# A change to a kernel

A Trainium2 kernel in raw Bass. Each change is traced through the code before it is run; then its result is given, and at the end why.

## The inputs

From the reference program:

~~~python
D_MODEL = 1024
BATCH = 1
SEQ = 1024
DEPTH = 1
MIX_WIDTH = D_MODEL
GLA_WIDTH = MIX_WIDTH // 2
GLA_HEADS = 4
GLA_DV = GLA_WIDTH // GLA_HEADS
GLA_DK = GLA_DV // 2
GLA_GATE_RANK = 16
GLA_GATE_NORMALIZER = 16.0
GLA_CHUNK = 64
SB_WIDTH = MIX_WIDTH - GLA_WIDTH
SB_HEAD_DIM = 64
SB_HEADS = SB_WIDTH // SB_HEAD_DIM
SB_BLOCK = 128
MEM_LEN = 256
MEM_HEADS = 4
MEM_HEAD_DIM = D_MODEL // MEM_HEADS
D_FF = -(-8 * D_MODEL // (3 * 256)) * 256
RMS_EPS = 1e-6
GLA_QK_W = GLA_HEADS * GLA_DK
GLA_V_W = GLA_HEADS * GLA_DV
IN_SIZES = (GLA_QK_W, GLA_QK_W, GLA_V_W, GLA_V_W, GLA_GATE_RANK, SB_WIDTH, SB_WIDTH, SB_WIDTH)
D_IN = sum(IN_SIZES)
kernel_name = "hybrid_gla_stickbreaking_memxattn_swiglu"
_drawn_inputs = setup_inputs
def setup_inputs(seed: int = 0) -> dict:
    key = jax.random.key(seed)
    ks = jax.random.split(key, 24)
    f32 = jnp.float32
    def w(k, shape, fan_in):
        return jax.random.normal(k, (DEPTH,) + shape, f32) * (fan_in ** -0.5)
    def gain(k, n):
        return 1.0 + 0.01 * jax.random.normal(k, (DEPTH, n), f32)
    return {
        "x": jax.random.normal(ks[0], (BATCH, SEQ, D_MODEL), f32),
        "mem": jax.random.normal(ks[1], (BATCH, MEM_LEN, D_MODEL), f32),
        "mix_norm_w": gain(ks[2], D_MODEL),
        "w_in": w(ks[3], (D_MODEL, D_IN), D_MODEL),
        "w_gk_up": w(ks[4], (GLA_GATE_RANK, GLA_QK_W), GLA_GATE_RANK),
        "b_gk": 0.1 * jax.random.normal(ks[5], (DEPTH, GLA_QK_W), f32),
        "gla_norm_w": gain(ks[6], GLA_DV),
        "sb_norm_w": gain(ks[7], SB_HEAD_DIM),
        "w_out": w(ks[8], (MIX_WIDTH, D_MODEL), MIX_WIDTH),
        "xattn_norm_w": gain(ks[9], D_MODEL),
        "mem_norm_w": gain(ks[10], D_MODEL),
        "w_mq": w(ks[11], (D_MODEL, D_MODEL), D_MODEL),
        "w_mkv": w(ks[12], (D_MODEL, 2 * D_MODEL), D_MODEL),
        "mq_norm_w": gain(ks[13], MEM_HEAD_DIM),
        "mk_norm_w": gain(ks[14], MEM_HEAD_DIM),
        "w_mo": w(ks[15], (D_MODEL, D_MODEL), D_MODEL),
        "ffn_norm_w": gain(ks[16], D_MODEL),
        "w_gate_up": w(ks[17], (D_MODEL, 2 * D_FF), D_MODEL),
        "w_down": w(ks[18], (D_FF, D_MODEL), D_FF),
    }
def setup_inputs(seed=0):
    import zlib
    import numpy as np
    out = dict(_drawn_inputs(seed))
    spreads = {}
    factors = {'mix_norm_w': 4.708,
     'b_gk': 3.433,
     'gla_norm_w': 8.0,
     'sb_norm_w': 8.0,
     'xattn_norm_w': 8.0,
     'mem_norm_w': 8.0,
     'mq_norm_w': 8.0,
     'mk_norm_w': 8.0,
     'ffn_norm_w': 8.0}
    for name, (base, spread) in spreads.items():
        noise = np.random.default_rng([zlib.crc32(name.encode()), seed]).standard_normal(out[name].shape)
        drawn = base * np.exp(spread * noise) if base else spread * noise
        out[name] = __import__('jax').numpy.asarray(drawn.astype(out[name].dtype))
    for name, factor in factors.items():
        out[name] = (out[name] * factor).astype(out[name].dtype)
    return out
~~~

## The kernel

This version passes the check below. Parts that the changes do not touch are left out, as marked.

~~~python
from contextlib import ExitStack
import concourse.bass as bass
from concourse import mybir
ACT = mybir.ActivationFunctionType
ALU = mybir.AluOpType
AX = mybir.AxisListType
F32 = mybir.dt.float32
F32R = mybir.dt.float32r
ds = bass.ds
P = 128
SEQ = 1024
D = 1024
KT = D // P
TT = SEQ // P
HALF = 512
PW = 256
MEM = 256
DFF = 2816
EPS = 1e-6
GH, GDK, GDV = 4, 64, 128
# ... lines 21 to 23 left out
NHEADS_SB = 8
MASKED = -1.0e30
LINEAR = 40.0
COL_QG, COL_KG, COL_VG, COL_GG, COL_GK, COL_QS, COL_KS, COL_VS = 0, 256, 512, 1024, 1536, 1552, 2064, 2576
# ... lines 28 to 34 stand in the diff
NCH = DFF // PW
def starts():
    at, g, a, d, w = {}, 0, 0, 0, 0
    for name, ng, na, nd, nw in PHASES:
        at[name] = (g, a, d, w)
        g, a, d, w = g + ng, a + na, d + nd, w + nw
    return at
AT = starts()
FFN_G, FFN_A, FFN_D, FFN_W = AT["ffn"]
def panel_ends():
    ends = []
    for name, ng, _, _, nw in PHASES:
        for n in range(nw):
# ... lines 48 to 53 stand in the diff
    def mark(self, ins):
        ins.then_inc(self.sem, 1)
        self.done += 1
    def settle(self):
        self.eng.wait_ge(self.sem, self.done + self.more)
# ... lines 59 to 63 left out
def build(nc, x, mem, mix_norm_w, w_in, w_gk_up, b_gk, gla_norm_w, sb_norm_w, w_out,
# ... lines 65 to 67 left out
    mem_t = mem.rearrange("b (t p) d -> p (b t) d", p=P)
# ... lines 69 to 80 left out
    assert len(panels) == FFN_W == len(PANEL_END)
    with ExitStack() as ctx:
        BASE = 16512
        def at(name, kb, shape, dt=F32):
            return nc.alloc_sbuf_tensor_at(name, shape, dt, offset=BASE + int(kb * 1024))
        def sem(name):
            return ctx.enter_context(nc.semaphore(name))
        raw = [at(f"raw{s}", 8 * s, [P, KT, PW]) for s in range(3)]
        whi = [at(f"whi{s}", 24 + 16 * s, [P, KT, PW], F32R) for s in range(3)]
        wlo = [at(f"wlo{s}", 32 + 16 * s, [P, KT, PW], F32R) for s in range(3)]
        LENT_RAW, LENT = 16, 56
        H = 72
        hhi = at("hhi", H, [P, KT, SEQ], F32R)
# ... lines 94 to 100 stand in the diff
        nones = at("nones", C + 1, [P, P])
        gmask = at("gmask", C + 1.5, [P, P])
        smask = at("smask", C + 2, [P, P])
        negm = at("negm", C + 2.5, [P, P])
# ... lines 105 to 109 left out
        rstd = at("rstd", C + 5, [P, 32])
# ... lines 111 to 114 left out
        gout = at("gout", M, [P, TT, 512])
        kx = [at(f"kx{b}", M + 16 + 4 * b, [P, 2, NSB, P]) for b in range(2)]
        bsum = at("bsum", M + 24, [P, 2, SEQ])
# ... lines 118 to 120 left out
        gtmp = at("gtmp", M + 16, [P, 2, SEQ])
        lrt = at("lrt", LENT, [16, SEQ])
        qx = [at(f"qx{b}", LENT + 3 * b, [P, 3, 2, P]) for b in range(2)]
        at_sb = at("at_sb", LENT + 6, [P, 2, 2, P])
        kdt = at("kdt", LENT + 8, [P, 2 * P])
        state = at("state", LENT + 9, [P, 2, P])
        decay = [at(f"decay{b}", LENT + 10 + 0.125 * b, [P, 2]) for b in range(2)]
        gsq = at("gsq", LENT + 10.5, [P, 512])
        qs = at("qs", M + 16, [P, 4, SEQ])
# ... lines 130 to 135 stand in the diff
        sp_ = [at(f"sp{b}", H + 20 + 4 * b, [P, SEQ]) for b in range(2)]
        later = [at(f"later{b}", H + 28 + 4 * b, [P, SEQ]) for b in range(2)]
        att = [at(f"att{b}", H + 36 + 4 * b, [P, SEQ]) for b in range(2)]
        osq = at("osq", H + 44, [P, 512])
        memx = at("memx", LENT_RAW, [P, 2, D])
        mhi = at("mhi", M + 16, [P, KT, MEM], F32R)
        mlo = at("mlo", M + 24, [P, KT, MEM], F32R)
        kraw = at("kraw", M, [P, 2, D])
        ksq = at("ksq", M + 8, [P, 8, PW])
        khat = at("khat", LENT, [P, KT, MEM])
        vmem = at("vmem", LENT + 8, [P, 2, D])
        qt = at("qt", M, [P, KT, SEQ])
        qsq = at("qsq", LENT_RAW, [P, 4, HALF])
        prob = at("prob", LENT_RAW, [P, 4, MEM])
        probt = at("probt", LENT_RAW + 4, [P, 8, P])
        fhi = at("fhi", M, [P, 2, SEQ], F32R)
        flo = at("flo", M + 8, [P, 2, SEQ], F32R)
        fgate = at("fgate", M + 16, [P, 4, HALF])
        fhid = at("fhid", M + 24, [P, 4, HALF])
        ps_all = ctx.enter_context(nc.psum_tensor("ps_all", [P, 8, HALF], F32))
        ps = [ps_all[:, b, :] for b in range(8)]
        raw_landed = [sem(f"raw_landed{s}") for s in range(3)]
        w_split = sem("w_split")
        x_landed = [sem(f"x_landed{n}") for n in range(2)]
        xr_landed = sem("xr_landed")
        small_landed = sem("small_landed")
        mem_landed = sem("mem_landed")
        out_landed = sem("out_landed")
# ... lines 164 to 170 stand in the diff
        g_kd, g_o, g_kv, g_s, g_r, g_out = (sem(n) for n in ("g_kd", "g_o", "g_kv", "g_s", "g_r", "g_out"))
        st_kq, st_z, st_a, st_l, st_sp = (sem(n) for n in ("st_kq", "st_z", "st_a", "st_l", "st_sp"))
        st_arg, st_att, st_av = (sem(n) for n in ("st_arg", "st_att", "st_av"))
        st_sq, st_ss, st_r, st_o = (sem(n) for n in ("st_sq", "st_ss", "st_r", "st_o"))
        kn_ready, q_copied, q_squared = sem("kn_ready"), sem("q_copied"), sem("q_squared")
        rq_ready = sem("rq_ready")
        c_s, c_nb, c_e, c_p, c_t, c_pt = (sem(n) for n in ("c_s", "c_nb", "c_e", "c_p", "c_t", "c_pt"))
        c_o, c_lo = sem("c_o"), sem("c_lo")
        f_hid, f_hi, f_lo = sem("f_hid"), sem("f_hi"), sem("f_lo")
        WC_MIX, WC_XA, WC_MEM, WC_FFN, WC_GLA, WC_SB, WC_MQ, WC_MK, WC_BGK = 0, 8, 16, 24, 32, 33, 34, 36, 38
        block = ctx.enter_context(nc.Block())
        @block.sync
        def _(sp):
            for hf in range(2):
                for t in range(4 * hf, 4 * hf + 4):
                    sp.dma_start(xres[:, t, :], x_t[:, t, :]).then_inc(x_landed[hf], 16)
                if hf == 0:
                    sp.wait_ge(consts_ready, 1)
                    rows = [(WC_MIX, mix_norm_w), (WC_XA, xattn_norm_w), (WC_MEM, mem_norm_w),
                            (WC_FFN, ffn_norm_w), (WC_GLA, gla_norm_w), (WC_MQ, mq_norm_w),
                            (WC_MK, mk_norm_w), (WC_BGK, b_gk)]
                    for r, w in rows:
                        n = w.shape[1] // P
                        sp.dma_start(wrows[r:r + n, :], w.rearrange("l (r c) -> (l r) c", c=P)).then_inc(small_landed, 16)
                    for j in range(2):
                        sp.dma_start(wrows[WC_SB:WC_SB + 1, 64 * j:64 * j + 64], sb_norm_w).then_inc(small_landed, 16)
                    sp.dma_start(wgu16[:, :], w_gk_up.rearrange("l r c -> (l r) c")).then_inc(small_landed, 16)
            for p, (view, col) in enumerate(panels):
                if p >= 2:
                    sp.wait_ge(w_split, p - 1)
                sp.dma_start(raw[p % 2][:], view[:, :, col:col + PW]).then_inc(raw_landed[p % 2], 16)
                if p == AT["wout"][3] + 1:
                    sp.wait_ge(st_o, NHEADS_SB)
                    for t in range(TT):
                        sp.dma_start(xres[:, t, :], x_t[:, t, :]).then_inc(xr_landed, 16)
                if p == AT["gv"][3]:
                    sp.dma_start(memx[:], mem_t).then_inc(mem_landed, 16)
            def load_gate(slot, c):
                sp.dma_start(raw[slot][:], wgu_v[:, :, ds(c * PW, PW)]).then_inc(raw_landed[slot], 16)
            def load_up(slot, c):
                sp.dma_start(raw[slot][:], wgu_v[:, :, ds(c * PW + DFF, PW)]).then_inc(raw_landed[slot], 16)
            def load_down(slot, c):
                dst = raw[slot][:].rearrange("p (k a) n -> p k (a n)", k=2)
                sp.dma_start(dst, wdn_v[:, ds(c * 2, 2), :]).then_inc(raw_landed[slot], 16)
# ... lines 215 to 221 stand in the diff
                sp.wait_ge(w_split, FFN_W + 1 + i * 3)
                load_down(0, i)
                sp.wait_ge(w_split, FFN_W + 2 + i * 3)
                load_up(1, i + 1)
            sp.wait_ge(w_split, FFN_W + 3 * (NCH - 1))
            load_down(2, NCH - 1)
            for t in range(TT):
                sp.wait_ge(dve_freed, FFN_D + (NCH - 1) * 16 + 2 * t + 2)
                sp.dma_start(out_t[:, t, :], xres[:, t, :]).then_inc(out_landed, 16)
            sp.wait_ge(out_landed, 16 * TT)
        @block.gpsimd
        def _(pool):
            st = Steps(pool, pool_step)
            for t, v in ((ident, 0.0), (tri, -1.0), (nones, -1.0), (gmask, 1.0), (smask, 1.0), (negm, MASKED), (ones1, 1.0)):
# ... lines 236 to 238 left out
            def tri_select(t, op, base, mult, step, fill):
                return pool.affine_select(out=t[:], in_=t[:], compare_op=op, fill=fill, base=base,
                                          pattern=[[step, P]], channel_multiplier=mult)
            st.mark(tri_select(ident, ALU.not_equal, 0, 1, -1, 1.0))
            st.mark(tri_select(tri, ALU.is_ge, 0, 1, -1, 0.0))
            st.mark(tri_select(gmask, ALU.is_ge, 0, -1, 1, 0.0))
            st.mark(tri_select(smask, ALU.is_gt, 0, -1, 1, 0.0))
            tri_select(negm, ALU.is_ge, 0, 1, -1, 0.0).then_inc(consts_ready, 1)
            def split(slot):
# ... lines 248 to 260 stand in the diff
            split(0)
            pool.wait_ge(raw_landed[1], n1 + 16)
            split(1)
            pool.wait_ge(c_lo, TT)
            with pool.Fori(0, NCH - 1) as i:
                st.enter(i, 6)
                pool.wait_ge(raw_landed[2], i * 16 + 16)
                pool.wait_ge(pe_groups, FFN_G - 12 + i * 24)
                split(2)
                pool.wait_ge(raw_landed[0], i * 16 + n0 + 32)
                pool.wait_ge(pe_groups, FFN_G + 4 + i * 24)
                split(0)
                pool.wait_ge(raw_landed[1], i * 16 + n1 + 32)
                pool.wait_ge(pe_groups, FFN_G + 8 + i * 24)
                split(1)
                st.leave(NCH - 1)
            pool.wait_ge(raw_landed[2], 16 * NCH)
            pool.wait_ge(pe_groups, FFN_G + 8 + (NCH - 2) * 24 + 4)
            split(2)
        @block.tensor
        def _(pe):
            def phase(name):
                _, a, d, _ = AT[name]
                if a:
# ... lines 285 to 301 stand in the diff
                pe.matmul(dst, s_lo, m_hi, start=False, stop=False)
                return pe.matmul(dst, s_hi, m_lo, start=False, stop=last)
            def feature_panel(slot, bank0, tiles=2, wait_free=None):
                for j in range(tiles):
                    for hf in range(2):
                        g = 2 * j + hf
                        if wait_free is not None:
                            wait_free(g)
                        c = slice(hf * HALF, (hf + 1) * HALF)
                        for k in range(KT):
                            ins = three(ps[bank0 + g], whi[slot][:, k, j * P:(j + 1) * P], wlo[slot][:, k, j * P:(j + 1) * P],
                                        hhi[:, k, c], hlo[:, k, c], k == 0, k == KT - 1)
                        ins.then_inc(pe_groups, 1)
            def token_panel(slot, bank0, a_hi, a_lo, tiles, wait_free=None):
                for t in range(tiles):
                    if wait_free is not None:
                        wait_free(t)
                    for k in range(KT):
                        ins = three(ps[bank0 + t][:, 0:PW], a_hi[:, k, t * P:(t + 1) * P], a_lo[:, k, t * P:(t + 1) * P],
                                    whi[slot][:, k, :], wlo[slot][:, k, :], k == 0, k == KT - 1)
                    ins.then_inc(pe_groups, 1)
            def feature_phase(name):
# ... lines 324 to 326 left out
                with pe.Fori(0, n // 2) as i:
                    for j in range(2):
                        pe.wait_ge(w_split, i * 2 + w0 + j + 1)
                        feature_panel((w0 + j) % 2, 4 * j, wait_free=lambda g: pe.wait_ge(act_freed, i * 8 + a0 + 4 * j + g - 7))
            def token_phase(name, freed, f0):
                w0 = AT[name][3]
                n = [nw for nm, _, _, _, nw in PHASES if nm == name][0]
                phase(name)
                with pe.Fori(0, n // 2) as i:
                    for j in range(2):
                        pe.wait_ge(w_split, i * 2 + w0 + j + 1)
                        token_panel((w0 + j) % 2, 0, hhi, hlo, TT,
                                    wait_free=lambda t: pe.wait_ge(freed, i * 16 + f0 + 8 * j + t - 7))
            pe.wait_ge(consts_ready, 1)
            pe.wait_ge(small_landed, 16 * 11)
            pe.transpose(ps[7][:, 0:40], wrows[:], ident[0:40, 0:40]).then_inc(wcols_turned, 1)
# ... lines 343 to 351 left out
            for pr in range(2):
                for hf in range(2):
                    pe.matmul(ps[2 * pr + hf], wgu16[:, pr * P:(pr + 1) * P], lrt[:, hf * HALF:(hf + 1) * HALF],
                              start=True, stop=True).then_inc(pe_groups, 1)
# ... lines 356 to 369 left out
            def gla_outputs(c, b):
                pe.wait_ge(g_at, c + 1)
                pe.wait_ge(g_s, c + 1)
                for h in range(GH):
                    pr, r = h // 2, h % 2
                    dst = ps[5 + r][:, pr * GDV:(pr + 1) * GDV]
# ... lines 376 to 440 left out
                    if m >= 1:
                        values(m - 1)
                values(15)
# ... lines 444 to 456 stand in the diff
                for j in range(2):
                    pe.wait_ge(w_split, i * 2 + w0 + j + 1)
                    token_panel((w0 + j) % 2, 2 * j, mhi, mlo, 2, wait_free=lambda t: pe.wait_ge(act_freed, i * 4 + a0 + 2 * j + t - 3))
            phase("kt")
            pe.wait_ge(kn_ready, 1)
            for q in range(4):
                for k in range(2):
                    for n in range(2):
                        c = 2 * q + k
# ... lines 466 to 472 stand in the diff
                for j in range(2):
                    pe.wait_ge(w_split, i * 2 + w0 + j + 1)
                    feature_panel((w0 + j) % 2, 0, wait_free=lambda g: pe.wait_ge(act_freed, i * 8 + a0 + 4 * j + g - 3))
                    pe.wait_ge(q_squared, i * 8 + 4 * j + 4)
                    pe.wait_ge(dve_freed, i * 2 + d0 + j)
# ... lines 478 to 481 left out
                    ins.then_inc(pe_groups, 1)
            phase("xatt")
            def mscores(t):
                if t >= 2:
                    pe.wait_ge(c_e, t - 1)
                b = 2 * (t % 2)
                for h in range(4):
                    for f in range(2):
# ... lines 490 to 499 stand in the diff
                for h in range(4):
                    for n in range(2):
# ... lines 502 to 507 stand in the diff
                for k in range(KT):
                    for n in range(2):
# ... lines 510 to 519 stand in the diff
                dn_lo = wlo[slot][:].rearrange("p (k a) n -> p k (a n)", k=2)
                for t in range(TT):
                    for cc in range(2):
                        g = 2 * t + cc
                        wait_free(g)
                        for k in range(2):
                            tk = slice(t * P, (t + 1) * P)
                            cs = slice(cc * HALF, (cc + 1) * HALF)
                            ins = three(ps[(4 + g) % 8], fhi[:, k, tk], flo[:, k, tk], dn_hi[:, k, cs], dn_lo[:, k, cs],
                                        k == 0, k == 1)
                        ins.then_inc(pe_groups, 1)
# ... lines 531 to 534 left out
            with pe.Fori(0, NCH - 1) as i:
                pe.wait_ge(w_split, i * 3 + FFN_W + 3)
                pe.wait_ge(act_freed, i * 4 + FFN_A + 4)
                feature_panel(2, 0, wait_free=lambda g: pe.wait_ge(dve_freed, i * 16 + FFN_D - 3 + g))
                pe.wait_ge(w_split, i * 3 + FFN_W + 4)
                pe.wait_ge(f_lo, i * 4 + 4)
                def down_free(g):
                    if 4 <= g < 8:
                        pe.wait_ge(act_freed, i * 4 + FFN_A + 4 + g - 3)
                    elif g >= 8:
                        pe.wait_ge(dve_freed, i * 16 + FFN_D + g - 7)
                down(0, down_free)
                pe.wait_ge(w_split, i * 3 + FFN_W + 5)
                feature_panel(1, 4, wait_free=lambda g: pe.wait_ge(dve_freed, i * 16 + FFN_D + 9 + g))
            pe.wait_ge(w_split, FFN_W + 3 * NCH)
            pe.wait_ge(f_lo, 4 * NCH)
            dl = FFN_D + 16 * (NCH - 1)
            down(2, lambda g: pe.wait_ge(dve_freed, dl if g < 8 else dl + g - 7))
        @block.scalar
        def _(act):
            st = Steps(act, act_step)
            def stats(srcs, junk, base, n, scale, ready):
                for j, s in enumerate(srcs):
                    st.mark(act.activation(junk(j), s, ACT.Square, accum_out=ssq[:, base + j:base + j + 1]))
                st.settle()
                inverse_root(base, n, scale, ready)
            def inverse_root(base, n, scale, ready):
# ... lines 562 to 567 stand in the diff
                    for k in range(KT):
                        g = hf * KT + k
                        act.wait_ge(pe_groups, g0 + g + 1)
                        wc = k_col(k) if k_col else col + k
                        act.activation(dst[:, k, hf * cols:(hf + 1) * cols], ps[g % 8][:, 0:cols], ACT.Identity,
                                       scale=wcols[:, wc:wc + 1]).then_inc(hi_ready, 1)
            act.preload_act_table_set("natural_log_exp_and_others")
            act.wait_ge(wcols_turned, 1)
# ... lines 576 to 582 stand in the diff
            for j in range(8):
                act.wait_ge(pe_groups, g0 + j + 1)
                dst = (qg if j < 4 else kg)[:, (j % 4) // 2, (j % 2) * HALF:(j % 2 + 1) * HALF]
                act.activation(dst, ps[j], ACT.Copy, scale=GDK ** -0.5 if j < 4 else 1.0).then_inc(act_freed, 1)
            for hf in range(2):
                act.wait_ge(pe_groups, AT["gk"][0] + hf + 1)
                act.activation(lrt[:, hf * HALF:(hf + 1) * HALF], ps[hf][0:16, :], ACT.Copy).then_inc(act_freed, 1)
            for j in range(4):
                act.wait_ge(pe_groups, AT["gkpre"][0] + j + 1)
                act.activation(bsum[:, j // 2, (j % 2) * HALF:(j % 2 + 1) * HALF], ps[j], ACT.Identity,
                               bias=wcols[:, WC_BGK + j // 2:WC_BGK + j // 2 + 1]).then_inc(act_freed, 1)
            act.wait_ge(act_freed, AT["gkpre"][1] + 4)
# ... lines 595 to 599 left out
            g0 = AT["gv"][0]
            for n, (dst, f) in enumerate(((gout, ACT.Silu), (vg, ACT.Copy))):
                with act.Fori(0, 2) as i:
                    for t in range(TT):
                        act.wait_ge(pe_groups, i * 8 + g0 + 16 * n + t + 1)
                        act.activation(dst[:, t, ds(i * PW, PW)], ps[t][:, 0:PW], f).then_inc(act_freed, 1)
# ... lines 606 to 616 left out
            def gla_turn(c, b, more):
# ... lines 618 to 620 left out
                stats([ps[5 + h % 2][:, h // 2 * GDV:(h // 2 + 1) * GDV] for h in range(GH)],
# ... lines 622 to 628 left out
                gla_turn(c, 0, True)
                gla_turn(c + 1, 1, True)
                st.leave((TT - 2) // 2)
# ... lines 632 to 637 stand in the diff
                    act.wait_ge(pe_groups, g0 + 8 * n + j + 1)
                    act.activation(dst[:, j // 2, (j % 2) * HALF:(j % 2 + 1) * HALF], ps[j], ACT.Copy,
                                   scale=sc).then_inc(act_freed, 1)
            g0 = AT["vs"][0]
            with act.Fori(0, 2) as i:
                for t in range(TT):
                    act.wait_ge(pe_groups, i * 8 + g0 + t + 1)
                    act.activation(vs[:, t, ds(i * PW, PW)], ps[t][:, 0:PW], ACT.Copy).then_inc(act_freed, 1)
            zb = [ps_all[:, 2 * b:2 * b + 2, :].rearrange("p b c -> p (b c)") for b in range(3)]
            with act.Fori(0, 4) as i:
# ... lines 648 to 674 left out
                    if m == 10:
                        head_rstd(0)
                head_squares(1)
# ... lines 678 to 687 stand in the diff
                    for j in range(4):
# ... lines 689 to 706 stand in the diff
                for j in range(4):
                    act.wait_ge(pe_groups, i * 5 + g0 + j + 1)
                    act.activation(qt[:, ds(i * 2 + j // 2, 1), (j % 2) * HALF:(j % 2 + 1) * HALF], ps[j],
                                   ACT.Copy).then_inc(act_freed, 1)
# ... lines 711 to 716 stand in the diff
                    act.wait_ge(c_t, t)
                b = 2 * (t % 2)
                for h in range(4):
                    ins = act.activation(prob[:, h, :], ps[b + h // 2][:, (h % 2) * MEM:(h % 2 + 1) * MEM], ACT.Exp,
# ... lines 721 to 734 stand in the diff
                    act.wait_ge(pe_groups, first + g + 1)
                    act.activation(fgate[:, g, :], ps[g], ACT.Silu).then_inc(act_freed, 1)
            def hidden_hi(first):
# ... lines 738 to 747 left out
        def _(dve):
            st = Steps(dve, dve_step)
            def prep(name, col, hi0, hi=hhi, lo=hlo, cols=HALF, halves=2, k_col=None):
                for hf in range(halves):
                    for k in range(KT):
                        g = hf * KT + k
                        dve.wait_ge(hi_ready, hi0 + g + 1)
                        wc = k_col(k) if k_col else col + k
                        c = slice(hf * cols, (hf + 1) * cols)
# ... lines 757 to 767 stand in the diff
                    for t in range(TT):
# ... lines 769 to 775 stand in the diff
            dve.wait_ge(g_log, 1)
            for pr in range(2):
                st.mark(dve.scalar_tensor_tensor(out=gtmp[:, pr, :], in0=bsum[:, pr, :], scalar=0.0, in1=gtmp[:, pr, :],
                                                 op0=ALU.min, op1=ALU.subtract))
            st.settle()
            for pr in range(2):
                for c in range(TT):
                    cc = slice(c * P, (c + 1) * P)
# ... lines 784 to 786 left out
            dve.wait_ge(consts_ready, 1)
            def gla_exponents(c, b):
# ... lines 789 to 791 left out
                st.mark(dve.tensor_tensor(kx[b][:], ref.unsqueeze(3).to_broadcast([P, 2, NSB, P]),
                                          bt.unsqueeze(2).to_broadcast([P, 2, NSB, P]), ALU.subtract))
# ... lines 794 to 800 left out
            def gla_decayed(c, b):
# ... lines 802 to 805 left out
                dve.tensor_tensor(qx[b][:, 2], qx[b][:, 2], kc, ALU.mult).then_inc(g_m, 1)
            def gla_turn(c, b, more):
# ... lines 808 to 817 left out
                for pr in range(2):
                    for r in range(2):
                        rows = slice(64 * r, 64 * r + 64)
                        ins = dve.scalar_tensor_tensor(out=state[rows, pr, :], in0=state[rows, pr, :],
                                                       scalar=decay[b][rows, pr:pr + 1],
                                                       in1=ps[3 + pr][rows, r * GDV:(r + 1) * GDV],
                                                       op0=ALU.mult, op1=ALU.add)
                ins.then_inc(g_s, 1)
                dve.wait_ge(g_r, c + 1)
                for h in range(GH):
                    g = gout[:, ds(c, 1), h * GDV:(h + 1) * GDV]
                    ins = dve.scalar_tensor_tensor(out=g, in0=ps[5 + h % 2][:, h // 2 * GDV:(h // 2 + 1) * GDV].unsqueeze(1),
                                                   scalar=rstd[:, h:h + 1], in1=g, op0=ALU.mult, op1=ALU.mult)
# ... lines 831 to 833 left out
            with dve.Fori(0, TT - 2, 2) as c:
                st.enter(c, 6, 2)
                gla_turn(c, 0, True)
                gla_turn(c + 1, 1, True)
# ... lines 838 to 843 stand in the diff
                st.enter(i, 42)
                def bounded(m):
                    c0 = (7 - m % 8) * P
                    dve.wait_ge(st_z, i * 16 + m + 1)
                    dve.tensor_scalar(el[m % 3][:, c0:SEQ], zb[m % 3][:, c0:SEQ], LINEAR, None, ALU.min).then_inc(st_a, 1)
                def softplus(m):
# ... lines 850 to 857 left out
                    dve.tensor_tensor(dg, dg, smask[:], ALU.mult).then_inc(st_sp, 1)
# ... lines 859 to 871 left out
                def head_out(r):
                    dve.wait_ge(st_r, i * 2 + r + 1)
                    dve.tensor_tensor(os_[:, :, ds(i * P + 64 * r, 64)], ps[6 + r].rearrange("p (t d) -> p t d", d=64),
                                      rstd[:, 8:16].unsqueeze(2).to_broadcast([P, TT, 64]), ALU.mult).then_inc(st_o, 1)
# ... lines 876 to 888 left out
                head_sums(1)
                head_out(1)
                st.leave(4)
# ... lines 892 to 917 stand in the diff
                for j in range(4):
                    dve.wait_ge(act_freed, i * 4 + AT["q"][1] + j + 1)
                    if j == 0:
                        dve.wait_ge(pe_groups, i * 5 + AT["q"][0])
                    qq = qt[:, ds(i * 2 + j // 2, 1), (j % 2) * HALF:(j % 2 + 1) * HALF]
                    dve.tensor_tensor(qsq[:, j:j + 1, :], qq, qq, ALU.mult).then_inc(q_squared, 1)
                dve.wait_ge(pe_groups, i * 5 + AT["q"][0] + 5)
                dve.tensor_copy(ssq[:, ds(i * 8, 8)], ps[4][:, 0:8]).then_inc(dve_freed, 1)
            dve.wait_ge(rq_ready, 1)
            rq = rstd[:].rearrange("p (h t) -> p h t", t=8)
            def maxima(t):
# ... lines 929 to 931 left out
                b = 2 * (t % 2)
                st.mark(dve.tensor_reduce(mxs[:, 0:4], ps_all[:, b:b + 2, :].rearrange("p b (h m) -> p (b h) m", h=2),
                                          AX.X, ALU.max))
# ... lines 935 to 940 stand in the diff
                st.mark(dve.reciprocal(mxs[:, 12:16], mxs[:, 8:12]))
                st.settle()
# ... lines 943 to 957 stand in the diff
                    dve.wait_ge(pe_groups, first_group + g + 1)
                    dve.wait_ge(act_freed, act_first + g + 1)
                    dve.tensor_tensor(fhid[:, g, :], ps[4 + g], fgate[:, g, :], ALU.mult).then_inc(f_hid, 1)
                for g in range(4):
                    dve.wait_ge(f_hi, n_first + g + 1)
                    c = slice((g % 2) * HALF, (g % 2 + 1) * HALF)
                    dve.tensor_tensor(flo[:, g // 2, c], fhid[:, g, :], fhi[:, g // 2, c].bitcast(F32),
                                      ALU.subtract).then_inc(f_lo, 1)
            def add_down(first_group):
                for g in range(16):
                    t, cc = g // 2, g % 2
                    dve.wait_ge(pe_groups, first_group + g + 1)
                    acc = xres[:, t, cc * HALF:(cc + 1) * HALF]
                    dve.tensor_tensor(acc, ps[(4 + g) % 8], acc, ALU.add).then_inc(dve_freed, 1)
# ... lines 972 to 993 left out
~~~

## The check

Each version is built for the chip and then run in the instruction-level simulator with its race detector on. The run must end, and the outputs must be finite and agree with the reference within bounds. A version can fail by a data race, a semaphore race, a deadlock, NaN or inf, wrong values, a read of memory that it has not written, or a refusal by the build. The simulator fills memory that was never written with NaN and refuses most reads of bytes that still belong to an earlier tile.

## Change 1, to the kernel above

~~~diff
--- before.py
+++ after.py
@@ -28,7 +28,7 @@
 PHASES = [
     ("h1", 16, 0, 16, 0), ("qkg", 8, 8, 0, 2), ("gk", 2, 2, 0, 1), ("gkpre", 4, 4, 0, 0),
     ("gv", 32, 32, 0, 4), ("gla", 0, 0, 0, 0), ("qks", 16, 16, 0, 4), ("vs", 16, 16, 0, 2),
-    ("stick", 0, 0, 0, 0), ("mix", 16, 0, 16, 0), ("wout", 32, 0, 32, 4), ("mem", 8, 0, 8, 0),
+    ("stick", 0, 0, 0, 0), ("mix", 16, 0, 16, 0), ("mem", 8, 0, 8, 0), ("wout", 32, 0, 32, 4),
     ("memkv", 16, 16, 0, 8), ("kt", 4, 4, 0, 0), ("h2", 16, 0, 16, 0), ("q", 20, 16, 4, 4),
     ("xatt", 0, 0, 0, 0), ("wmo", 32, 0, 32, 4), ("h3", 16, 0, 16, 0), ("ffn", 0, 0, 0, 0),
 ]
@@ -48,6 +48,8 @@
             ends.append(AT[name][0] + ng // nw * (n + 1))
     return ends
 PANEL_END = panel_ends()
+MKV_W = AT["memkv"][3]
+HI_ON_ACT = range(MKV_W, MKV_W + 10)
 class Steps:
     def __init__(self, eng, sem):
         self.eng, self.sem, self.done, self.more = eng, sem, 0, 0
@@ -94,7 +96,9 @@
         hlo = at("hlo", H + 32, [P, KT, SEQ], F32R)
         M, X = 136, 168
         xres = at("xres", X, [P, TT, D])
-        xn = at("xn", M, [P, TT, D])
+        junk_h = at("junk_h", H, [P, TT, D])
+        junk_m = at("junk_m", M, [P, TT, D])
+        diag = at("diag", LENT_RAW, [P, TT, P])
         C = 200
         ident = at("ident", C, [P, P])
         tri = at("tri", C + 0.5, [P, P])
@@ -130,6 +134,7 @@
         ks = at("ks", X, [P, 4, SEQ])
         vs = at("vs", X + 16, [P, TT, 512])
         os_ = at("os_", LENT, [P, TT, 512])
+        junk_os = at("junk_os", LENT, [P, 2, D])
         qcur = at("qcur", H, [P, SEQ])
         kcur = at("kcur", H + 4, [P, SEQ])
         el = [at(f"el{b}", H + 8 + 4 * b, [P, SEQ]) for b in range(3)]
@@ -164,7 +169,8 @@
         pe_groups, act_freed, dve_freed = sem("pe_groups"), sem("act_freed"), sem("dve_freed")
         consts_ready = sem("consts_ready")
         wcols_turned, wcols_ready = sem("wcols_turned"), sem("wcols_ready")
-        rstd_ready, xn_ready, hi_ready = sem("rstd_ready"), sem("xn_ready"), sem("hi_ready")
+        rstd_ready, diag_ready, hi_ready = sem("rstd_ready"), sem("diag_ready"), sem("hi_ready")
+        mem_scaled, w_hi = sem("mem_scaled"), sem("w_hi")
         act_step, dve_step, pool_step = sem("act_step"), sem("dve_step"), sem("pool_step")
         g_log = sem("g_log")
         g_x, g_e, g_m, g_t, g_a, g_at = (sem(n) for n in ("g_x", "g_e", "g_m", "g_t", "g_a", "g_at"))
@@ -215,7 +221,7 @@
             sp.wait_ge(w_split, FFN_W)
             load_gate(0, 0)
             load_up(1, 0)
-            sp.wait_ge(c_lo, TT)
+            sp.wait_ge(dve_freed, FFN_D)
             with sp.Fori(0, NCH - 1) as i:
                 sp.wait_ge(w_split, FFN_W + i * 3)
                 load_gate(2, i + 1)
@@ -248,13 +254,19 @@
                 st.mark(pool.tensor_tensor(ptick[:], ones1[:, 0:1], ones1[:, 0:1], ALU.mult))
                 st.mark(pool.tensor_copy(whi[slot][:], raw[slot][:]))
                 st.settle()
+                low(slot)
+            def low(slot):
                 pool.tensor_tensor(wlo[slot][:], raw[slot][:], whi[slot][:].bitcast(F32),
                                    ALU.subtract).then_inc(w_split, 1)
             for p in range(FFN_W):
                 pool.wait_ge(raw_landed[p % 2], 16 * (p // 2 + 1))
                 if p >= 2:
                     pool.wait_ge(pe_groups, PANEL_END[p - 2])
-                split(p % 2)
+                if p in HI_ON_ACT:
+                    pool.wait_ge(w_hi, p - MKV_W + 1)
+                    low(p % 2)
+                else:
+                    split(p % 2)
             n0, n1 = 16 * ((FFN_W + 1) // 2), 16 * (FFN_W // 2)
             pool.wait_ge(raw_landed[0], n0 + 16)
             pool.wait_ge(pe_groups, PANEL_END[FFN_W - 1])
@@ -285,17 +297,21 @@
                     pe.wait_ge(act_freed, a)
                 if d:
                     pe.wait_ge(dve_freed, d)
-            def prep(name, src, xn_base):
+            def prep(name, src, diag_base):
                 d0 = AT[name][2]
                 for hf in range(2):
-                    if xn_base is not None:
-                        pe.wait_ge(xn_ready, xn_base + 4 * hf + 4)
+                    if diag_base is not None:
+                        pe.wait_ge(diag_ready, diag_base + hf + 1)
                     for k in range(KT):
                         g = hf * KT + k
                         if g >= 8:
                             pe.wait_ge(dve_freed, d0 + g - 7)
                         for n in range(4):
-                            ins = pe.transpose(ps[g % 8][:, n * P:(n + 1) * P], src(4 * hf + n, k), ident[:])
+                            dst = ps[g % 8][:, n * P:(n + 1) * P]
+                            if diag_base is None:
+                                ins = pe.transpose(dst, src(4 * hf + n, k), ident[:])
+                            else:
+                                ins = pe.matmul(dst, src(4 * hf + n, k), diag[:, 4 * hf + n, :], start=True, stop=True)
                         ins.then_inc(pe_groups, 1)
             def three(dst, s_hi, s_lo, m_hi, m_lo, first, last):
                 pe.matmul(dst, s_hi, m_hi, start=first, stop=False)
@@ -444,13 +460,13 @@
             pe.wait_ge(st_o, NHEADS_SB)
             phase("mix")
             prep("mix", lambda t, k: gout[:, t, k * P:(k + 1) * P] if k < 4 else os_[:, t, (k - 4) * P:(k - 3) * P], None)
-            token_phase("wout", dve_freed, AT["wout"][2])
             phase("mem")
-            pe.wait_ge(xn_ready, 9)
+            pe.wait_ge(mem_scaled, 1)
             for k in range(KT):
                 for n in range(2):
                     ins = pe.transpose(ps[k][:, n * P:(n + 1) * P], memx[:, n, k * P:(k + 1) * P], ident[:])
                 ins.then_inc(pe_groups, 1)
+            token_phase("wout", dve_freed, AT["wout"][2])
             phase("memkv")
             w0, a0 = AT["memkv"][3], AT["memkv"][1]
             with pe.Fori(0, 4) as i:
@@ -466,7 +482,7 @@
                         ins = pe.transpose(ps[q][:, k * MEM + n * P:k * MEM + (n + 1) * P], kraw[:, n, c * P:(c + 1) * P], ident[:])
                 ins.then_inc(pe_groups, 1)
             phase("h2")
-            prep("h2", lambda t, k: xn[:, t, k * P:(k + 1) * P], 9)
+            prep("h2", lambda t, k: xres[:, t, k * P:(k + 1) * P], 2)
             phase("q")
             w0, a0, d0 = AT["q"][3], AT["q"][1], AT["q"][2]
             with pe.Fori(0, 2) as i:
@@ -490,10 +506,7 @@
                         ins = pe.matmul(ps[b + h // 2][:, (h % 2) * MEM:(h % 2 + 1) * MEM], qt[:, 2 * h + f, t * P:(t + 1) * P],
                                         khat[:, 2 * h + f, :], start=(f == 0), stop=(f == 1))
                 ins.then_inc(c_s, 1)
-            mscores(0)
-            for t in range(TT):
-                if t + 1 < TT:
-                    mscores(t + 1)
+            def mturn(t):
                 pe.wait_ge(c_p, t + 1)
                 if t >= 1:
                     pe.wait_ge(c_pt, t)
@@ -502,6 +515,7 @@
                         q = 2 * h + n
                         ins = pe.transpose(ps[4 + q // 4][:, (q % 4) * P:(q % 4 + 1) * P], prob[:, h, n * P:(n + 1) * P], ident[:])
                 ins.then_inc(c_t, 1)
+            def mvalues(t):
                 pe.wait_ge(c_pt, t + 1)
                 if t >= 1:
                     pe.wait_ge(c_lo, t)
@@ -510,10 +524,18 @@
                         ins = pe.matmul(ps[6 + k // 4][:, (k % 4) * P:(k % 4 + 1) * P], vmem[:, n, k * P:(k + 1) * P],
                                         probt[:, 2 * (k // 2) + n, :], start=(n == 0), stop=(n == 1))
                 ins.then_inc(c_o, 1)
+            mscores(0)
+            for t in range(TT):
+                if t + 1 < TT:
+                    mscores(t + 1)
+                if t >= 1:
+                    mvalues(t - 1)
+                mturn(t)
+            mvalues(TT - 1)
             pe.wait_ge(c_lo, TT)
             token_phase("wmo", dve_freed, AT["wmo"][2])
             phase("h3")
-            prep("h3", lambda t, k: xn[:, t, k * P:(k + 1) * P], 17)
+            prep("h3", lambda t, k: xres[:, t, k * P:(k + 1) * P], 4)
             phase("ffn")
             def down(slot, wait_free):
                 dn_hi = whi[slot][:].rearrange("p (k a) n -> p k (a n)", k=2)
@@ -562,6 +584,8 @@
                 st.mark(act.activation(lnv[:, base:base + n], ssq[:, base:base + n], ACT.Ln, bias=EPS, scale=scale))
                 st.settle()
                 act.activation(rstd[:, base:base + n], lnv[:, base:base + n], ACT.Exp, scale=-0.5).then_inc(ready, 1)
+            def token_stats(hf, junk):
+                stats([xres[:, 4 * hf + n, :] for n in range(4)], lambda j: junk[:, 4 * hf + j, :], 4 * hf, 4, 1.0 / D, rstd_ready)
             def prep(name, col, dst=hhi, cols=HALF, halves=2, k_col=None):
                 g0 = AT[name][0]
                 for hf in range(halves):
@@ -576,7 +600,7 @@
             act.activation(wcols[:], ps[7][:, 0:40], ACT.Copy).then_inc(wcols_ready, 1)
             for hf in range(2):
                 act.wait_ge(x_landed[hf], 64)
-                stats([xres[:, 4 * hf + n, :] for n in range(4)], lambda j: xn[:, 4 * hf + j, :], 4 * hf, 4, 1.0 / D, rstd_ready)
+                token_stats(hf, junk_h)
             act.wait_ge(wcols_ready, 1)
             prep("h1", WC_MIX)
             g0 = AT["qkg"][0]
@@ -632,6 +656,8 @@
             gla_turn(TT - 2, 0, True)
             gla_turn(TT - 1, 1, False)
             act.wait_ge(g_out, TT)
+            act.wait_ge(mem_landed, 16)
+            stats([memx[:, n, :] for n in range(2)], lambda j: junk_os[:, j, :], 16, 2, 1.0 / D, rstd_ready)
             g0 = AT["qks"][0]
             for n, (dst, sc) in enumerate(((qs, 64 ** -0.5), (ks, 1.0))):
                 for j in range(8):
@@ -678,10 +704,18 @@
                 head_rstd(1)
                 st.leave(4)
             prep("mix", 0, k_col=lambda k: WC_GLA if k < 4 else WC_SB)
-            act.wait_ge(mem_landed, 16)
-            act.wait_ge(dve_freed, AT["mem"][2])
-            stats([memx[:, n, :] for n in range(2)], lambda j: kraw[:, j, :], 16, 2, 1.0 / D, rstd_ready)
             prep("mem", WC_MEM, dst=mhi, cols=MEM, halves=1)
+            def high(n, i=None):
+                p = MKV_W + n
+                landed = 16 * (p // 2 + 1)
+                act.wait_ge(raw_landed[p % 2], landed if i is None else i * 16 + landed)
+                act.activation(whi[p % 2][:], raw[p % 2][:], ACT.Identity).then_inc(w_hi, 1)
+            for n in range(2):
+                act.wait_ge(pe_groups, PANEL_END[MKV_W + n - 2])
+                high(n)
+            act.wait_ge(dve_freed, AT["wout"][2] + 32)
+            for hf in range(2):
+                token_stats(hf, junk_h)
             g0 = AT["memkv"][0]
             for n, dst in enumerate((kraw, vmem)):
                 with act.Fori(0, 2) as i:
@@ -689,18 +723,18 @@
                         act.wait_ge(pe_groups, i * 4 + g0 + 8 * n + j + 1)
                         act.activation(dst[:, j % 2, ds(i * 2 * PW + (j // 2) * PW, PW)], ps[j][:, 0:PW],
                                        ACT.Copy).then_inc(act_freed, 1)
+                        if j % 2:
+                            high(4 * n + j // 2 + 2, i)
                 if n == 0:
                     act.wait_ge(act_freed, AT["memkv"][1] + 8)
                     stats([kraw[:, n2, h * PW:(h + 1) * PW] for n2 in range(2) for h in range(4)],
-                          lambda j: ksq[:, j, :], 0, 8, 1.0 / 256, rstd_ready)
+                          lambda j: ksq[:, j, :], 8, 8, 1.0 / 256, rstd_ready)
             for q in range(4):
                 act.wait_ge(pe_groups, AT["kt"][0] + q + 1)
                 for k in range(2):
                     ins = act.activation(khat[:, 2 * q + k, :], ps[q][:, k * MEM:(k + 1) * MEM], ACT.Identity,
                                          scale=kcomb[:, k:k + 1])
                 ins.then_inc(act_freed, 1)
-            for hf in range(2):
-                stats([xres[:, 4 * hf + n, :] for n in range(4)], lambda j: xn[:, 4 * hf + j, :], 4 * hf, 4, 1.0 / D, rstd_ready)
             prep("h2", WC_XA)
             g0 = AT["q"][0]
             with act.Fori(0, 4) as i:
@@ -711,6 +745,11 @@
             act.wait_ge(dve_freed, AT["q"][2] + 4)
             inverse_root(0, 32, 1.0 / 256, rq_ready)
             act.wait_ge(rq_ready, 1)
+            def mout(t):
+                act.wait_ge(c_o, t + 1)
+                for n in range(2):
+                    act.activation(hhi[:, 4 * n:4 * n + 4, t * P:(t + 1) * P], ps[6 + n].rearrange("p (k c) -> p k c", k=4),
+                                   ACT.Identity).then_inc(hi_ready, 1)
             for t in range(TT):
                 act.wait_ge(c_nb, t + 1)
                 if t >= 1:
@@ -721,14 +760,14 @@
                                          bias=mxs[:, 4 + h:5 + h], scale=rstd[:, h * 8 + t:h * 8 + t + 1],
                                          accum_out=mxs[:, 8 + h:9 + h])
                 ins.then_inc(c_e, 1)
+                if t >= 1:
+                    mout(t - 1)
                 act.wait_ge(c_t, t + 1)
                 act.activation(probt[:], ps_all[:, 4:6, :].rearrange("p b c -> p (b c)"), ACT.Copy).then_inc(c_pt, 1)
-                act.wait_ge(c_o, t + 1)
-                for n in range(2):
-                    act.activation(hhi[:, 4 * n:4 * n + 4, t * P:(t + 1) * P], ps[6 + n].rearrange("p (k c) -> p k c", k=4), ACT.Identity).then_inc(hi_ready, 1)
-            act.wait_ge(dve_freed, AT["h3"][2])
+            mout(TT - 1)
             for hf in range(2):
-                stats([xres[:, 4 * hf + n, :] for n in range(4)], lambda j: xn[:, 4 * hf + j, :], 4 * hf, 4, 1.0 / D, rstd_ready)
+                act.wait_ge(dve_freed, AT["h3"][2] - 4 + 4 * hf)
+                token_stats(hf, junk_m)
             prep("h3", WC_FFN)
             def gates(first):
                 for g in range(4):
@@ -757,11 +796,12 @@
                         dve.scalar_tensor_tensor(out=lo[:, k, c], in0=ps[g % 8][:, 0:cols], scalar=wcols[:, wc:wc + 1],
                                                  in1=hi[:, k, c].bitcast(F32), op0=ALU.mult,
                                                  op1=ALU.subtract).then_inc(dve_freed, 1)
-            def normalise(ready0, src, dst):
+            def diagonals(ready0):
                 for hf in range(2):
                     dve.wait_ge(rstd_ready, ready0 + hf + 1)
                     for t in range(4 * hf, 4 * hf + 4):
-                        dve.tensor_scalar(dst[:, t, :], src[:, t, :], rstd[:, t:t + 1], None, ALU.mult).then_inc(xn_ready, 1)
+                        ins = dve.tensor_scalar(diag[:, t, :], ident[:], rstd[:, t:t + 1], None, ALU.mult)
+                    ins.then_inc(diag_ready, 1)
             def add_panels(name):
                 g0 = AT[name][0]
                 with dve.Fori(0, 4) as i:
@@ -769,7 +809,8 @@
                         dve.wait_ge(pe_groups, i * 8 + g0 + t + 1)
                         acc = xres[:, t, ds(i * PW, PW)]
                         dve.tensor_tensor(acc, ps[t][:, 0:PW], acc, ALU.add).then_inc(dve_freed, 1)
-            normalise(0, xres, xres)
+            dve.wait_ge(consts_ready, 1)
+            diagonals(0)
             dve.wait_ge(wcols_ready, 1)
             prep("h1", WC_MIX, 0)
             dve.memset(state[:], 0.0).then_inc(g_s, 1)
@@ -838,6 +879,10 @@
                 st.leave((TT - 2) // 2)
             gla_turn(TT - 2, 0, True)
             gla_turn(TT - 1, 1, False)
+            dve.wait_ge(rstd_ready, 3)
+            for n in range(2):
+                ins = dve.tensor_scalar(memx[:, n, :], memx[:, n, :], rstd[:, 16 + n:17 + n], None, ALU.mult)
+            ins.then_inc(mem_scaled, 1)
             zb = [ps_all[:, 2 * b:2 * b + 2, :].rearrange("p b c -> p (b c)") for b in range(3)]
             dve.wait_ge(act_freed, AT["stick"][1])
             with dve.Fori(0, 4) as i:
@@ -892,26 +937,21 @@
             hi_n = 16
             prep("mix", 0, hi_n, k_col=lambda k: WC_GLA if k < 4 else WC_SB)
             hi_n += 16
+            prep("mem", WC_MEM, hi_n, hi=mhi, lo=mlo, cols=MEM, halves=1)
+            hi_n += 8
             dve.wait_ge(xr_landed, 16 * TT)
             add_panels("wout")
-            dve.wait_ge(rstd_ready, 3)
-            for n in range(2):
-                ins = dve.tensor_scalar(memx[:, n, :], memx[:, n, :], rstd[:, 16 + n:17 + n], None, ALU.mult)
-            ins.then_inc(xn_ready, 1)
-            prep("mem", WC_MEM, hi_n, hi=mhi, lo=mlo, cols=MEM, halves=1)
-            hi_n += 8
+            diagonals(3)
             st.mark(dve.tensor_tensor(kcomb[:], wcols[:, WC_MQ:WC_MQ + 2], wcols[:, WC_MK:WC_MK + 2], ALU.mult))
             st.settle()
             st.mark(dve.tensor_scalar(kcomb[:], kcomb[:], 1.0 / 16, None, ALU.mult))
             st.settle()
-            dve.wait_ge(rstd_ready, 4)
+            dve.wait_ge(rstd_ready, 6)
             for n in range(2):
                 for h in range(4):
                     kk = kraw[:, n, h * PW:(h + 1) * PW]
-                    ins = dve.tensor_scalar(kk, kk, rstd[:, 4 * n + h:4 * n + h + 1], None, ALU.mult)
+                    ins = dve.tensor_scalar(kk, kk, rstd[:, 8 + 4 * n + h:9 + 4 * n + h], None, ALU.mult)
             ins.then_inc(kn_ready, 1)
-            dve.wait_ge(act_freed, AT["h2"][1])
-            normalise(4, xres, xn)
             prep("h2", WC_XA, hi_n)
             hi_n += 16
             with dve.Fori(0, 4) as i:
@@ -935,6 +975,13 @@
                 st.settle()
                 dve.scalar_tensor_tensor(out=mxs[:, 4:8], in0=mxs[:, 0:4], scalar=-1.0, in1=rq[:, :, t],
                                          op0=ALU.mult, op1=ALU.mult).then_inc(c_nb, 1)
+            def mlow(t):
+                for n in range(2):
+                    dve.wait_ge(hi_ready, hi_n + 2 * t + n + 1)
+                    tk = slice(t * P, (t + 1) * P)
+                    ins = dve.tensor_tensor(hlo[:, 4 * n:4 * n + 4, tk], ps[6 + n].rearrange("p (k c) -> p k c", k=4),
+                                            hhi[:, 4 * n:4 * n + 4, tk].bitcast(F32), ALU.subtract)
+                ins.then_inc(c_lo, 1)
             maxima(0)
             for t in range(TT):
                 dve.wait_ge(c_e, t + 1)
@@ -943,15 +990,12 @@
                 dve.tensor_tensor(prob[:], prob[:], mxs[:, 12:16].unsqueeze(2).to_broadcast([P, 4, MEM]), ALU.mult).then_inc(c_p, 1)
                 if t + 1 < TT:
                     maxima(t + 1)
-                for n in range(2):
-                    dve.wait_ge(hi_ready, hi_n + 2 * t + n + 1)
-                    tk = slice(t * P, (t + 1) * P)
-                    ins = dve.tensor_tensor(hlo[:, 4 * n:4 * n + 4, tk], ps[6 + n].rearrange("p (k c) -> p k c", k=4),
-                                            hhi[:, 4 * n:4 * n + 4, tk].bitcast(F32), ALU.subtract)
-                ins.then_inc(c_lo, 1)
+                if t >= 1:
+                    mlow(t - 1)
+            mlow(TT - 1)
             hi_n += 2 * TT
             add_panels("wmo")
-            normalise(6, xres, xn)
+            diagonals(6)
             prep("h3", WC_FFN, hi_n)
             def hidden(first_group, act_first, n_first):
                 for g in range(4):
~~~

### Trace

**Step 1. Hunks in order.**
- PHASES: "mem" moves ahead of "wout"; group, act and dve bases shift.
- `MKV_W`, `HI_ON_ACT`: ten weight panels get their high part from the scalar engine.
- Buffers: `xn` goes. `junk_h` at H (72 to 104 KB), `junk_m` at M (136 to 168), `diag` at `LENT_RAW` (4 KB), `junk_os` at LENT (8 KB).
- Semaphores: `xn_ready` is replaced by `diag_ready`; `mem_scaled` and `w_hi` are added.
- Sync: the FFN gate becomes `dve_freed, FFN_D`.
- Pool: `low` is separated from `split`.
- PE: `prep` multiplies by `diag`; mem precedes wout; cross-attention is skewed through `mturn` and `mvalues`.
- ACT: `token_stats`, early mem stats, `high`, `mout`.
- DVE: `diagonals`, early mem scaling, `mlow`, and rstd columns 8 to 15 for k.

**Step 2. Phase bases and the split of work on panels.** Panel counts before memkv are 2+1+4+4+2+4 = 17, so `MKV_W` is 17 and the set is 17 to 26. The "mem" entry has no panels, so panel numbers are unchanged.

`high(0)` is p=17, slot 1, with landed 16*9 = 144; `high(1)` is p=18, slot 0, with 160. They wait for `PANEL_END[15]` and `PANEL_END[16]`, so the PE has finished with those whi slots.

In the loop with n=0, i=0, j=1, `high(2, i)` is p=19, after the wait for g0+2, which is the end of panel 17. At i=1 the same call means p=21, with 16 more on the same slot. With n=1 the calls reach n=9, p=26. Total increments are 2+8 = 10, and Pool waits for `p - MKV_W + 1`, at most 10.

Can raw be overwritten while ACT reads it? Panel p+2 is loaded after `w_split` reaches p+1, which `low(p)` supplies after its `w_hi` wait. That closes it. ACT reading and writing SBUF here is legal.

**Step 3. `rstd_ready` counts.** Increments in order are h1 1 and 2, mem 3, h2 4 and 5, k 6, h3 7 and 8. The waits are `diagonals(0)` 1 and 2, mem 3, `diagonals(3)` 4 and 5, k 6, `diagonals(6)` 7 and 8. All agree. K statistics use columns 8 to 15, so they leave columns 0 to 7 for the diagonals.

`diag_ready` gives 2 per phase, and the PE bases are 2 for h2 and 4 for h3. The h1 PE call is in a left-out line; base 0 would fit.

**Step 4. Skewed cross-attention.** At t=1 the PE does `mscores(2)` (c_e ≥ 1), `mvalues(0)` (c_pt ≥ 1), `mturn(1)` (c_p ≥ 2, c_pt ≥ 1). ACT at t=1 does exp, then `mout(0)` on c_o ≥ 1, then the copy on c_t ≥ 2. DVE ends t=1 with `mlow(0)`.

At t=4, `mvalues(3)` needs c_lo ≥ 3, which is `mlow(2)`, in DVE's trip 3. That needs `mout(2)`, in ACT's trip 3, on c_o ≥ 3, from `mvalues(2)` in PE's trip 3. No cycle appears. The tail calls with t=7 match on all three engines. `probt` is rewritten only after `mout(t-1)` has seen c_o ≥ t, so the earlier reader has finished.

**Step 5. Who else owns the bytes of `diag`?** `diag = at("diag", LENT_RAW, [P, TT, P])` with `LENT_RAW` 16 takes 8*128*4 = 4096 bytes per partition, that is 16 to 20 KB. The unchanged line `memx = at("memx", LENT_RAW, [P, 2, D])` takes 16 to 24 KB. The whole of `diag` lies inside the first half of `memx`.

When is `memx` written? In the sync panel loop: `if p == AT["gv"][3]: sp.dma_start(memx[:], mem_t)`. The panels before gv are 2+1 = 3, so this is p=3. Before it, p=2 waits `w_split` ≥ 1 and p=3 waits `w_split` ≥ 2.

Who supplies `w_split` 2? Pool at p=0 and p=1. There `pool.wait_ge(raw_landed[p % 2], 16)` is the only wait in the loop, since `if p >= 2` guards the `pe_groups` wait. `split` itself settles only on Pool's own steps. So `w_split` 2 means that two panels have landed and been split; it says nothing of h1.

**Step 6. Does anything else order that DMA after h1's use of `diag`?** The h1 use is DVE's `diagonals(0)`, writing after `consts_ready` and `rstd_ready` 1 and 2, and then the PE reading `diag[:, 4 * hf + n, :]` for 16 groups.

Sync's earlier waits are `consts_ready` and `w_split` only. Neither follows from `rstd_ready`, `diag_ready` or `pe_groups`. The first Pool step that depends on the PE is p=2, waiting for `PANEL_END[0]`, and it yields `w_split` 3, one more than sync needs.

In the other direction, DVE does not wait for `mem_landed` before `diagonals(0)`. The only printed wait on it is ACT's, after the GLA turns.

So the 1 MiB write of `memx` and both the DVE writes and PE reads of `diag` are unordered. Before the change h1 scaled `xres` in place and had no buffer in this range, so the early load was harmless.

**Step 7. Does the overlap do real damage too?** If the load lands during h1, the PE multiplies by mem data in place of diagonals. If `diag` is written after it, the first 4 KB of each `memx` row is spoiled. Either gives wrong values, but the missing order exists on every schedule and is met at the start of the run.

The Trainium skill's DMA page says the ordering a kernel author has is the completion semaphore, so queue position cannot stand in for the missing wait.

**Step 8. Later uses of the same bytes.** `diagonals(3)` follows `add_panels("wout")`, long after the PE read `memx`, since DVE's mem prep consumed those groups through `hi_ready`. `qsq` follows h2's prep on DVE. `diagonals(6)` follows `add_panels("wmo")`, so `prob` is finished with. The new sync gate `dve_freed, FFN_D` holds `load_gate(2, 1)` off until h3's diagonals have been read. These close.

**Step 9. Junk buffers.** `junk_os` covers 56 to 64 KB, over `qx` and `at_sb`, and is written after `g_out` TT; those readers feed the last output. `junk_h` in memkv waits for `dve_freed` at wout+32, so the PE has finished with `hhi` and `hlo`. `junk_m` in h3 waits for wmo additions, after `qt` was last read. No fault found in these.

**Step 10. Weighing.** Panel counts, semaphore counts and the skewed loop hold. The one fault is `diag` laid over `memx` while the mem load keeps its early place behind `w_split` 2. The forecast is that the race detector reports the `memx` DMA against the h1 accesses to `diag`, ahead of any comparison of outputs.

Verdict before the run: it fails with a data race (chance of passing: 4 in 100).

### Result

The version failed with a data race.

~~~text
RaceCondition: Single-core race (core 0)
WRITE(memx_114) without proper synchronization with prior op READ(diag_63) which is PE instruction #30, but this WRITE is only synchronized with PE instructions through #0. The current op is SDMA packets on HWDGE queue of SP (qSPDynamicHW) engines 0,1,2,3,4,5,6,7,8,9,10,11,12,13,14,15 (#23 on engine 0).
Prior Instruction I-581 :  PE Matmult out=[dt.float32@ps_all_set+3584:[[4096, 128], [1, 128]]] in=[dt.float32@diag_63_set:[[1024, 128], [1, 128]], dt.float32@xres_60_set+896:[[8192, 128], [1, 128]]] start_tensor_calc=True stop_tensor_calc=True tile_size=(128, 128) tile_position=(0, 0) 
Current Instruction I-158 :  SP DMACopy out=[dt.float32@memx_114_set:[[2048, 128], [1024, 2], [1, 1024]]] in=[dt.float32@in_mem_set:[[1024, 128], [131072, 2], [1, 1024]]] queue=qSPDynamicHW mode=Copy oob_is_err=True cce_op=AluOpType.bypass single_packet=False ant_dge_precooked=True  update:S[mem_landed]+=16
~~~

## Trying a fix

Steps 5 and 6 found this fault. The WRITE is the load of `memx_114`, I-158. The READ is of `diag_63`: Matmult I-581, PE instruction #30, in h1 group 8 of 16. "Through #0" confirms that sync waits for no PE work. The repair must order the load behind all 16 groups.

~~~diff
--- before.py
+++ after.py
@@ -211,4 +211,5 @@
                         sp.dma_start(xres[:, t, :], x_t[:, t, :]).then_inc(xr_landed, 16)
                 if p == AT["gv"][3]:
+                    sp.wait_ge(pe_groups, AT["qkg"][0])
                     sp.dma_start(memx[:], mem_t).then_inc(mem_landed, 16)
             def load_gate(slot, c):
~~~

`AT["qkg"][0]` is 16, so the load starts after the last h1 matmul. Those matmuls follow `diag_ready`, which covers the DVE writes too. Later `pe_groups` increments come from the same engine, after the counted ones, so the wait is unambiguous. No deadlock is expected: h1 needs only inputs that sync issued before the panel loop. The remaining risk is a second fault in the junk buffers, `high` or the skewed loop that this race hid. Chance of passing: 88 in 100.

The patched version passed the check.

The pass confirms that the one wait cures the race. Sixteen groups are exactly h1's, so nothing is over-ordered. It gives up the overlap of the `memx` load with h1. Issuing the load at panel 4, behind `w_split` 3, is an untried alternative. "h1 needs only inputs that sync issued" is too narrow: h1 also needs Pool's constants (`consts_ready`). The patched version was not run on a chip.

## Why change 1 failed

When a DMA fills a tensor whose bytes other engines used before it through another tensor, semaphores must order the DMA after every write and read of that earlier use. The Trainium skill's DMA page says that DMA engines do not wait on semaphores, and that any wait happens on the issuing sequencer before dispatch. So here sync has to wait for the PE before it issues the load.

In the original kernel the early load was safe: h1 used `normalise(0, xres, xres)`, and `diag` did not exist.

A chip is exposed too, since by the code no semaphore joins the two; corruption there was not run.

The trace in hindsight. The forecast was right. Steps 5 and 6 decided it, and both hold. Step 1 is wrong in one detail: no act base shifts, since "mem" and "wout" both have an act count of 0. The group and dve bases of these two phases move, and the panel base of "wout" does not.

Step 3's base for the h1 call on PE rests on a left-out line; the passing run supports it. Step 9 leans on left-out GLA lines for the last readers before `g_out`. The patched version, which adds only the one wait, shows that the check found no fault in the panel split, the `rstd_ready` counts, the skewed loop or the junk buffers. The two kinds of wrong value in step 7 were not run. The trace named no second fault, and none showed.

To carry over. When a new buffer takes a fixed address, list every tensor already placed on those bytes and put the uses of all of them in order. Check that semaphores, directly or through a chain, or one engine's own completed work, order each use after all writes and reads of the use before it. Look above all at loads issued early as prefetch. Here the `memx` load must come after h1's use of `diag`, and h2's use of `diag` after the last read of `memx`.
